# A change to a kernel

A Trainium2 kernel in Tile. Each change is traced through the code before it is run; then its result is given, and at the end why.

## The inputs

From the reference program:

~~~python
D_MODEL = 1024
BATCH = 1
SEQ = 256
DEPTH = 2
GRID_W = 64
N_META = 16
HEAD_DIM = 64
ATTN_HEADS = 8
ATTN_KV_HEADS = 2
ATTN_GROUP = ATTN_HEADS // ATTN_KV_HEADS
ATTN_WIDTH = ATTN_HEADS * HEAD_DIM
ATTN_KV_WIDTH = ATTN_KV_HEADS * HEAD_DIM
NA_HEADS = 8
NA_WIDTH = NA_HEADS * HEAD_DIM
NA_KH_MAX = 8
NA_KW = 16
Q_BLOCK = 128
ROPE_THETA = 10000.0
EPS = 1e-6
IN_SPLITS = (ATTN_WIDTH, ATTN_KV_WIDTH, ATTN_KV_WIDTH, ATTN_WIDTH,
             NA_WIDTH, NA_WIDTH, NA_WIDTH, NA_WIDTH, D_MODEL, D_MODEL)
IN_COLS = ATTN_WIDTH * 2 + ATTN_KV_WIDTH * 2 + NA_WIDTH * 4 + D_MODEL * 2
DEPTH_2 = 1
PLE_DIM = 256
D_FF = 2816
GLA_HEADS = 4
GLA_DK = 128
GLA_DV = 256
GLA_LOWRANK = 16
GLA_TAU = 16.0
GLA_CHUNK = 64
DSA_HEADS = 8
DSA_LATENT = 128
IDX_HEADS = 8
IDX_DIM = 64
TOPK_MAX = 256
REL_BUCKETS = 32
REL_MAX_DIST = 128
D_IN = sum(IN_SIZES)
_drawn_inputs = setup_inputs
def setup_inputs(seed=0):
    out = dict(first_inputs(seed))
    for name, value in second_inputs(seed + 1).items():
        if name != "x":
            out[name + "_2"] = value
    return out
def setup_inputs(seed=0):
    import zlib
    import numpy as np
    out = dict(_drawn_inputs(seed))
    spreads = {}
    factors = {'norm_g': 3.783,
     'q_norm_g': 8.0,
     'k_norm_g': 8.0,
     'na_rpb': 4.697,
     'gla_alpha_b_2': 4.781,
     'gla_out_norm_2': 3.929,
     'ckv_norm_2': 5.708,
     'ffn2_norm_2': 3.33,
     'ple_norm_2': 6.654}
    for name, (base, spread) in spreads.items():
        noise = np.random.default_rng([zlib.crc32(name.encode()), seed]).standard_normal(out[name].shape)
        drawn = base * np.exp(spread * noise) if base else spread * noise
        out[name] = __import__('jax').numpy.asarray(drawn.astype(out[name].dtype))
    for name, factor in factors.items():
        out[name] = (out[name] * factor).astype(out[name].dtype)
    return out
~~~

## The kernel

This version passes the check below. Parts that the changes do not touch are left out, as marked.

~~~python
from contextlib import ExitStack
from inspect import isgenerator
import numpy as np
import concourse.bass as bass
import concourse.tile as tile
from concourse import mybir
from concourse._compat import with_exitstack
F32 = mybir.dt.float32
F32R = mybir.dt.float32r
I32 = mybir.dt.int32
U8 = mybir.dt.uint8
AF = mybir.ActivationFunctionType
OP = mybir.AluOpType
AX = mybir.AxisListType
PSUM = bass.MemoryType.PSUM
# ... lines 16 to 19 left out
P = 128
# ... lines 21 to 37 left out
_W = {"c0": (("ident", 128), ("avg", 8)), "c1": (("cos", NT), ("sin", NT), ("winmask", 320)),
# ... lines 39 to 47 left out
def hybrid_kernel(ctx: ExitStack, tc: tile.TileContext, wst, xt, pt, gains, c0, c1, c2, lmaskc, alpha, relb, rpb, gfin, out):
    nc = tc.nc
    V, S, G, PE = nc.vector, nc.scalar, nc.gpsimd, nc.tensor
# ... lines 51 to 64 left out
        return ps.tile([P, 512], F32, tag=tag, name=nm(tag), bufs={"mm": 3, "at": 4, "st": 1}[tag])
    def view(ap, dims):
        return bass.AP(tensor=ap.tensor, offset=ap.offset, ap=[ap.ap[0]] + dims)
    def mm(o, l, r, start=True, stop=True):
        PE.matmul(o, l, r, start=start, stop=stop)
# ... lines 70 to 80 left out
    def split_hi(c, o=0, w=CH):
        if c < n_chunk:
            if o == 0:
                his[c] = room(c, "whi")
            s = slice(o * P, (o + w) * P)
            S.activation(his[c][:, s], raws[c][:, s], AF.Copy)
    def split_lo(c, o=0, w=CH):
        if c < n_chunk:
            if o == 0:
                los[c] = room(c, "wlo")
            s = slice(o * P, (o + w) * P)
# ... lines 92 to 111 left out
        pe.mode = mode
        return pe, *rest
    def flush(most=99):
        gs = []
        while pending and (pending[0][2] is None or pending[0][2]()) and most > 0:
# ... lines 117 to 121 left out
        while gs:
            gs = [g for g in gs if next(g, gs) is not gs]
# ... lines 124 to 130 left out
    def defer(f):
        if late[0] is None:
# ... lines 133 to 135 left out
    def tick(c=None):
        late[0] = []
        advance(True)
        if c is not None:
            split_hi(c)
        if c is not None and FIRST_C <= c < FIRST_C + 6:
# ... lines 142 to 145 left out
        else:
# ... lines 147 to 150 left out
            if c is not None:
# ... lines 152 to 156 left out
    def spawn(name, g):
        def run():
            yield from g
        s = (name, run())
        sides.append(s)
    def finish(*names):
        while any(n not in done for n in names) or pending:
            tick()
    def step(pe=None, p1=None, p2=None):
        for f in (pe, p1, p2):
            if f and f is pe and firsts[0] is not None:
                firsts[0].append((getattr(f, "mode", FULL), f))
            elif f:
                f()
            yield
    def rest(n=1):
        for _ in range(3 * n):
            yield
    def lane(events):
        for k in range(max(e[0] for e in events) + 1):
            gs = [step(*f()) for j, f in events if j == k]
            for _ in range(3):
                for g in gs:
                    next(g)
                yield
    def weights(n):
        c, o = divmod(pos[0], CH)
        assert o + n <= CH
        pos[0] += n
        s = slice(o * P, (o + n) * P)
        return his[c][:, s], los[c][:, s]
    def used():
        c, o = divmod(pos[0], CH)
        if o == 0:
            his.pop(c - 1), los.pop(c - 1)
            tick(c + AHEAD - 1)
    def proj(acts, n, evac, need=None, work=1):
        b = bank("mm")[:, :n]
        last = len(acts) - 1
        for k in range(last + 1):
            xh, xl = acts[k]
            wh, wl = weights(1)
            mm(b, wh, xh[:, :n], start=k == 0, stop=False)
            mm(b, wh, xl[:, :n], start=False, stop=False)
            mm(b, wl, xh[:, :n], start=False, stop=k == last)
            if k == last:
                pending.append([evac, b, need, work])
            used()
    def triple(b, hl, wts, i, first, last):
        t = slice(i * P, (i + 1) * P)
        mm(b, hl[0][:, t], wts[0], start=first, stop=False)
        mm(b, hl[1][:, t], wts[0], start=False, stop=False)
        mm(b, hl[0][:, t], wts[1], start=False, stop=last)
    def split(x, scale, n=NT, pool=None):
        if pool:
            hi, lo = til([P, n], "hid", 44, F32R, pool), til([P, n], "hid", 44, F32R, pool)
        else:
            hi, lo = act(n, F32R), act(n, F32R)
        split_into((hi, lo), x, scale)
        return hi, lo
    def split_into(hl, x, scale, soon=False):
        S.activation(hl[0], x, AF.Copy, scale=scale)
        def lo():
            V.scalar_tensor_tensor(hl[1], x, scale, hl[0].bitcast(F32), op0=OP.mult, op1=OP.subtract)
        if soon:
            lo()
        else:
            defer(lo)
    def rsqrt(m, w, tag, between=()):
        y, t = til([P, w], "ny" + tag, 2), til([P, w], "nt" + tag, 2)
        V.tensor_scalar(y.bitcast(I32), m.bitcast(I32), -0.5, float(0x5F3759DF), op0=OP.mult, op1=OP.add)
        between = list(between)
        for _ in range(3):
            V.tensor_tensor(t, y, m, op=OP.mult)
            V.scalar_tensor_tensor(t, t, -0.5, y, op0=OP.mult, op1=OP.mult)
            V.scalar_tensor_tensor(y, t, 1.5, y, op0=OP.add, op1=OP.mult)
            if between:
                between.pop(0)()
        return y
    def rsqrt1(m, mh, between=()):
        y, t = til([P, 1], "nyf", 2, pool=q4), til([P, 1], "ntf", 2, pool=q4)
        V.tensor_scalar(y.bitcast(I32), m.bitcast(I32), -0.5, float(0x5F3759DF), op0=OP.mult, op1=OP.add)
        for k in range(3):
            V.scalar_tensor_tensor(t, y, mh, y, op0=OP.mult, op1=OP.mult)
            V.scalar_tensor_tensor(y, t, 1.5, y, op0=OP.add, op1=OP.mult)
            if k == 1:
# ... lines 243 to 251 stand in the diff
            self.xs, self.hl, self.accs, self.rb = [], [], [], None
        def add(self, x):
            self.parts(x)
            self.squares(self.k - 1)
        def parts(self, x):
            self.xs.append(x)
            g = self.g[:, self.k:self.k + 1]
            self.hl.append(split(x[:, :self.n], g, self.n))
            self.k += 1
        def squares(self, k):
            for i, g in enumerate((1.0,) if self.inner is None else (1.0, self.inner[:, k:k + 1])):
                sq = act(self.n) if k else til([P, NT], "sqacc", 2)[:, :self.n]
                S.activation(sq, self.xs[k][:, :self.n], AF.Square, scale=g)
                if k:
                    defer(lambda i=i, sq=sq: V.tensor_tensor(self.accs[i], self.accs[i], sq, op=OP.add))
                else:
# ... lines 268 to 274 stand in the diff
            v = til([P, 4], "nv", 2)
            def pe():
                G.memset(v, 1.0)
                for j, acc in enumerate(self.accs):
                    for i in range(nt):
                        w = min(P, n - i * P)
                        mm(b[:w, 4 * j + i:4 * j + i + 1], acc[:, i * P:i * P + w], one_x)
            def p1():
                V.tensor_scalar(v[:, :2], b[:, :2], EPS, None, op0=OP.add)
                if nt == 3:
                    V.tensor_scalar(v[:n - 256, 2:3], b[:n - 256, 2:3], EPS, None, op0=OP.add)
                self.v = v
                self.rc = rsqrt(v, 4, "v")
                if self.inner is not None:
                    self.outer = self.rc
                    u = til([P, 4], "nu")
                    V.reciprocal(u[:, :2], v[:, :2])
                    V.tensor_tensor(u[:, :2], u[:, :2], b[:, 4:6], op=OP.mult)
                    V.tensor_scalar(u[:, :2], u[:, :2], EPS, None, op0=OP.add)
                    self.rc = til([P, 4], "nrc")
                    V.tensor_tensor(self.rc[:, :2], self.outer[:, :2], rsqrt(u[:, :2], 2, "u"), op=OP.mult)
            yield from step(pe, p1)
            if not bc:
                return
# ... lines 299 to 307 stand in the diff
                if self.inner is not None:
                    self.orb = act(n)
                    S.activation(self.orb, bb[:, 256:256 + n], AF.Copy)
                self.rb = rb
            yield from step(pe, p1)
    def silu2(b, rb, n):
        z, t = act(n), act(n)
        V.tensor_tensor(z, b, rb, op=OP.mult)
        S.activation(t, z, AF.Tanh, scale=0.5)
        defer(lambda: V.scalar_tensor_tensor(t, t, 1.0, z, op0=OP.add, op1=OP.mult))
        return t
    def gate(b, rb, n, t=None):
        t = act(n) if t is None else t
        V.tensor_tensor(t, b, rb, op=OP.mult)
        S.activation(t, t, AF.Tanh, scale=0.5)
        return t
    cns = {}
    def load_consts(c, src, pool, w=None):
        t = til([P, C_OFF[c]], c, pool=pool)
        w = w or C_OFF[c]
        nc.sync.dma_start(t[:, :w], src[:, :w])
        for n, w in _W[c]:
            cns[n] = t[:, C_OFF[n][0]:C_OFF[n][0] + w]
    b1 = ctx.enter_context(ExitStack())
    q1 = b1.enter_context(tc.tile_pool(name="q1", bufs=1))
    gn = sb.tile([P, N_GAIN], F32, name="gn")
    til([P, 40], "pad0")
    xs = [act() for _ in range(8)]
    pieces = [(k * FIRST // CH, k * FIRST % CH, FIRST) for k in range(8)]
    S.dma_start(gn, gains)
    for k in range(8):
        nc.sync.dma_start(xs[k], xt[:, k, :])
        load(*pieces[k])
    zero, zb = act(), bank("st")
    V.memset(zero, 0.0)
    S.activation(act(1), zero[:, :1], AF.Copy)
    for _ in range(N_WARM):
        mm(zb[:, :NT], zero[:, :P], zero)
    til([P, 16], "pad1")
    norm = Norm(gn[:, G_NORM:], NT)
    for k, x in enumerate(xs):
        norm.parts(x)
        split_hi(*pieces[k])
        split_lo(*pieces[k])
        if k == 1:
            load_consts("c0", c0, sb)
            load_consts("c1", c1, q1, 2 * NT)
        if k == 3:
            nc.sync.dma_start(cns["winmask"], c1[:, 2 * NT:])
        if k > 4:
            norm.squares(k - 5)
    ptt = sb.tile([P, 2, NR], F32, tag="ptt", name="ptt")
    nc.sync.dma_start(ptt, pt)
    ident, avg = cns["ident"], cns["avg"]
    one_x, half_h, one_128, one_256, eps_x = avg[:, 0:1], avg[:, 1:3], avg[:, 3:4], avg[:, 4:5], avg[:, 5:7]
    def group(evacs):
        bs = [bank("at")[:, :NT] for _ in evacs]
        for k, (xh, xl) in enumerate(norm.hl):
            for b in bs:
                wh, wl = weights(1)
                mm(b, wh, xh, start=k == 0, stop=False)
                mm(b, wh, xl, start=False, stop=False)
                mm(b, wl, xh, start=False, stop=k == 7)
        c = pos[0] // CH
        for i in range(c):
            his.pop(i), los.pop(i)
        for o in (0, 4):
            split_hi(c, o, 4)
            split_lo(c, o, 4)
        for k in range(3, 8):
            norm.squares(k)
        split_hi(c + 1)
        split_lo(c + 1)
        pending.extend([e, b, None, 2] for e, b in zip(evacs, bs))
        held = pending[2:]
        del pending[2:]
        tick(c + 2)
        pending.extend(held)
    RW = 8 * 4 * 79
    pitch = RW + 32
    rows = []
    for l in range(2):
        t = dr.tile([P, pitch], F32, name=f"rows{l}")
        rows.append(t)
# ... lines 392 to 400 left out
    def load_rows(l):
        for qr in range(4):
            nc.sync.dma_start(bass.AP(tensor=rows[l].tensor, offset=rows[l].offset + 32 * qr * (pitch - 1),
# ... lines 404 to 407 left out
    def load_bias(l, bl):
        if l == 0:
            yield from load_rows(0)
        for c in range(2):
            t = til([P, 8, 176], "bias", 2, pool=q1)
            bl.append(t)
            for kr in range(4):
                nc.sync.dma_start(t[:, :, 40 * kr:40 * kr + 40],
                                  bass.AP(tensor=rows[l].tensor, offset=rows[l].offset + kr * 79 + 39 - 8 * c,
# ... lines 417 to 423 left out
    def softmax2(srcs, scales, outs, eng=None):
# ... lines 425 to 428 left out
        def p2():
            n = len(srcs)
            V.reciprocal(su[:, 2:2 + n], su[:, 0:n])
            if eng is None:
                for i, o in enumerate(outs):
                    V.tensor_scalar(o, o, su[:, 2 + i:3 + i], None, op0=OP.mult)
        if eng is S:
# ... lines 436 to 440 left out
    def layer(norm, l, nxt):
# ... lines 442 to 467 left out
        spawn(f"bias{l}", load_bias(l, bias))
        def stats():
            if l == 0:
                yield from rest()
                G.tensor_copy(accm, view(norm.accs[0][:, NR:NT], [[0, 8], [1, NM]]))
            yield from norm.stats()
        spawn(f"stats{l}", stats())
# ... lines 475 to 501 left out
        def side_a():
# ... lines 503 to 523 left out
            v, rc = norm.v, norm.rc
            def p1():
# ... lines 526 to 528 left out
                V.scalar_tensor_tensor(hm[:NM, 20:22], v[:NM, 2:3].to_broadcast([NM, 2]), EPS, st[:NM, 20:22],
                                       op0=OP.mult, op1=OP.add)
                if meta_q:
                    for kv in range(2):
                        s = slice(64 * kv, 64 * kv + 64)
# ... lines 534 to 541 left out
            kvs = [(slice(64 * kv, 64 * kv + 64), slice(NM * (1 - kv), NM * (1 - kv) + NT)) for kv in range(2)]
            def pe():
                hr = st8["hr"]
                bcast([hb[:, i] for i in range(3)], kb_)
                for i in range(3):
                    w = min(P, NT - i * P)
                    PE.transpose(bv[:w, i * P:i * P + P], st8["vraw"][:, i * P:i * P + w], ident)
            def p1():
                V.tensor_tensor(kT[:, NM:], st8["kr"], kb_[:, :NT], op=OP.mult)
                G.tensor_copy(kT[:, :NM], kT[:, NR + NM:])
                for i in range(3):
                    w = min(P, NT - i * P)
                    S.activation(va[:w, i], bv[:w, i * P:i * P + P], AF.Copy, scale=rc[:w, i:i + 1])
# ... lines 555 to 576 left out
            def meta_turn():
                b = bank("at")
                pt = pts["m"] = til([P, 3, P], "pmt", pool=q1)
                def pe():
                    for i in range(3):
                        w = min(P, NT - i * P)
                        PE.transpose(b[:w, i * P:(i + 1) * P], prs["m"][:, i * P:i * P + w], ident)
# ... lines 584 to 595 left out
            def turn(g):
# ... lines 597 to 600 left out
                q = slice(i * P, (i + 1) * P)
                def pe():
                    for j, o in enumerate((0, P, 304, 304 + P)):
                        PE.transpose(b[:, j * P:(j + 1) * P], pr[:, o:o + P], ident)
                    PE.transpose(b3[:48, :P], pr[:, NR:304], ident)
# ... lines 606 to 637 left out
        spawn(f"a{l}", side_a())
# ... lines 639 to 655 left out
        def parts(b, w):
            PE.transpose(b[:, :P], w[:, :P], ident)
            PE.transpose(b[:, P:256], w[:, 240:], ident)
            PE.transpose(b[:112, 256:384], w[:, P:240], ident)
# ... lines 660 to 684 left out
        def ev_qb(b):
# ... lines 686 to 692 left out
            if meta_q:
                for h in range(2):
                    s = slice(64 * h, 64 * h + 64)
# ... lines 696 to 698 left out
        spawn(f"vt{l}", vt_side())
# ... lines 700 to 703 left out
        def side_b():
# ... lines 705 to 717 left out
            def meta_turn():
                b = bank("at")
                pt = pts["m"] = til([P, P], "pmb", pool=q1)
                return (lambda: PE.transpose(b[:NM, :P], prs["m"], ident),
                        lambda: V.tensor_copy(pt[32:48], b[:NM, :P]))
            def scores(g):
# ... lines 724 to 727 left out
                w = slice(192 * c, 192 * c + 176)
                def pe():
                    for h, b in enumerate(bs):
                        s = slice(64 * h, 64 * h + 64)
# ... lines 732 to 740 left out
            def turn(g):
                b = bank("at")
                def pe():
                    parts(b, prb[g % NPB])
                def p1():
                    pt = pts[g] = ptb[g % 3]
                    S.activation(pt[:, :256], b[:, :256], AF.Copy)
                    for c in range(2):
                        k = slice(64 * c, 64 * c + 48)
                        V.tensor_copy(pt[k, (2 + c) * P:(3 + c) * P], b[k, 256:384])
                    if meta_q:
                        G.tensor_copy(pt[32:48, 4 * P:], pts["m"][32:48, NM * g:NM * g + NM])
                return pe, p1
            def outputs(t):
                o = bank("at")
                halves = [(slice(64 * h, 64 * h + 64), pts.pop(2 * t + h)) for h in range(2)]
                def pe():
                    for s, pt in halves:
                        mm(o[s, :n], vws[t][:112, 2, s], pt[:112, 2 * P:2 * P + n], stop=False)
                    for c in range(2):
                        for s, pt in halves:
                            mm(o[s, c * P:(c + 1) * P], vws[t][:, c, s], pt[:, c * P:(c + 1) * P], start=False, stop=c == 1)
                def p1():
                    oz = act(n)
                    nat = [[64, 4], [32, 2], [1, 32]]
                    V.tensor_tensor(view(oz, nat), view(o, [[32, 4], [128, 2], [1, 32]]), view(szb[t], nat), op=OP.mult)
                    if meta_q:
                        V.tensor_tensor(oz[:, NR:], o[:, NR:NT], szb[t][:, NR:], op=OP.mult)
                    ob.append(split(oz, 0.5, n))
                return tiled(COLS, pe, p1)
            ev = [(1 + 2 * g, lambda g=g: scores(g)) for g in range(8)]
            ev += [((10, 14, 17, 21)[t], lambda t=t: outputs(t)) for t in range(4)]
            ev += [(6 + 2 * g, lambda g=g: turn(g)) for g in range(8)]
            if meta_q:
                ev += [(0, meta_scores), (4, meta_turn)]
            yield from lane(ev)
        spawn(f"b{l}", side_b())
        for z in (sza, szb):
            for _ in range(4):
                proj(hl, n, lambda b, z=z: z.append(silu2(b, norm.rb[:, :n], n)))
        ga, gb, mix = [], [], []
        def gates(lst, k):
            for _ in range(k):
                proj(hl, n, lambda b: lst.append(gate(b, norm.rb[:, :n], n, til([P, NT], "gate", 16, pool=q1)[:, :n])))
        gates(ga, 8)
        gates(gb, 3)
        finish(f"a{l}")
        for j in range(8):
            def ev(b, j=j):
                V.scalar_tensor_tensor(ga[j], ga[j], 1.0, b, op0=OP.add, op1=OP.mult)
            proj(oa, n, ev)
        finish(f"b{l}")
        for j in range(8):
            def ev(b, j=j):
                V.scalar_tensor_tensor(gb[j], gb[j], 1.0, b, op0=OP.add, op1=OP.mult)
                yield
                V.tensor_tensor(ga[j], ga[j], gb[j], op=OP.add)
                yield
                mix.append((act(n, F32R), act(n, F32R)))
                if j == 7:
                    yield
                split_into(mix[-1], ga[j], 0.5, j > 5)
            proj(ob, n, ev)
            if j in (1, 3, 5):
                gates(gb, (0, 1, 0, 2, 0, 2)[j])
        finish()
        for j in range(8):
            def ev(b, j=j):
                x = act(n)
                V.tensor_tensor(x, b, norm.xs[j][:, :n], op=OP.add)
                nxt.add(x)
            proj(mix, n, ev)
        finish()
    nxt = Norm(gn[:, G_NORM + 8:], NT)
    layer(norm, 0, nxt)
    g2 = sb.tile([P, 8], F32, name="g2")
    G.tensor_tensor(g2, gn[:, G_FIN1:G_FIN1 + 8], gn[:, G_FFN1:G_FFN1 + 8], op=OP.mult)
    norm, nxt = nxt, Norm(g2, NR, gn[:, G_FIN1:])
    phl = [split(ptt[:, k], 0.5, NR) for k in range(2)]
    layer(norm, 1, nxt)
# ... lines 821 to 827 stand in the diff
                V.scalar_tensor_tensor(x, norm.xs[k], gn[:, G_FIN1 + k:G_FIN1 + k + 1], norm.orb,
                                       op0=OP.mult, op1=OP.mult)
                norm.xs[k] = x
            yield from step(None, None, p2)
    spawn("fin1", normed())
    def ffn(norm, nxt, pad=0):
        hl = norm.hl
        fs = ExitStack()
        q2 = fs.enter_context(tc.tile_pool(name=nm("q2"), bufs=1))
        if pad:
            til([P, pad], "padf", pool=q2)
        hid, zs = [], []
        def ev_g(b):
            z = act(NR)
            V.tensor_tensor(z, b, norm.rb, op=OP.mult)
            S.activation(z, z, AF.Silu)
            zs.append(z)
        def ev_u(b):
            z = zs.pop(0)
            V.tensor_tensor(z, b, z, op=OP.mult)
            hid.append(split(z, 0.5, NR, q2))
        for j in range(22):
            proj(hl, NR, ev_g, norm.ready)
            proj(hl, NR, ev_u)
        for j in range(8):
            def ev(b, j=j):
                x = act(NR)
                V.tensor_tensor(x, b, norm.rb, op=OP.mult)
                V.tensor_tensor(x, x, norm.xs[j], op=OP.add)
                nxt.add(x)
            proj(hid, NR, ev)
        finish()
        fs.close()
    ffn(norm, nxt, 32)
    norm, nxt = nxt, Norm(gn[:, G_FFN2:], NR)
    def mixer(norm, nxt):
        hl = norm.hl
        es = ExitStack()
        q3 = es.enter_context(tc.tile_pool(name="q3", bufs=1))
        ctxv = {}
        def small(shape, tag, bufs=1):
            return til(shape, tag, bufs, pool=q3)
        def big(dt=F32):
            return til([P, 4 * NR], "big", 10, dt, q3)
        spawn("mstats", norm.stats())
        load_consts("c2", c2, q3)
        tri, causal = cns["tri"], cns["causal"]
        al = small([P, 512], "al")
        G.memset(al, 0.0)
        nc.sync.dma_start(al[64:81], alpha)
        rel = small([32, 8], "rel")
        nc.sync.dma_start(rel, relb)
        lf = act(6 * 32)
        nc.sync.dma_start(lf, lmaskc.rearrange("p l t -> p (l t)"))
        lmask = til([P, 6, 32], "lmask", dt=U8, pool=q3)
        small([P, 40], "padm")
        toe = [big() for _ in range(2)]
        def toeplitz():
            b = bank("at")
            tb = small([8, 512], "tb")
            def pe():
                mm(b[:8], rel, cns["onehot"][:32])
            tb1 = dr.tile([8, 512], F32, name="tb1")
            def p1():
                V.tensor_copy(tb, b[:8])
                nc.sync.dma_start(tb1, tb)
                G.tensor_copy(lmask.rearrange("p l t -> p (l t)"), lf)
            yield from step(pe, p1)
            yield from rest(2)
            for i in range(2):
                nc.sync.dma_start(toe[i].rearrange("p (h s) -> p h s", h=4),
                                  bass.AP(tensor=tb1.tensor, offset=tb1.offset + 2048 * i + 129,
                                          ap=[[1, P], [512, 4], [1, NR]]))
                yield from step()
        ik, gal = act(NR), act(NR)
        iw = small([P, 2, 8], "iw")
        sc = small([P, 384], "sc")
        halves = ((0, slice(0, P)), (1, slice(P, 384)))
        def ev_misc(b):
            rb = norm.rb
# ... lines 908 to 915 left out
        def decays():
            st = bank("st")
            for i in range(2):
                b = bank("at")
                def pe():
                    if i == 0:
                        for j in range(2):
                            PE.transpose(st[:, j * P:(j + 1) * P], gal[:, j * P:(j + 1) * P], ident)
                    mm(b, gal[:, i * P:(i + 1) * P], al)
                def p1():
                    if i == 0:
                        V.scalar_tensor_tensor(iw, view(st[:, 96:], [[P, 2], [1, 8]]), 8.0 ** -0.5,
                                               view(norm.rc[:, 0:2], [[1, 2], [0, 8]]), op0=OP.mult, op1=OP.mult)
                    w = slice(i * 512, (i + 1) * 512)
# ... lines 930 to 955 left out
        def index():
            for t in range(4):
                while len(iqs) <= t:
                    yield from step()
                for i, w in halves:
# ... lines 961 to 963 left out
                    def pe():
                        for h, b in enumerate(bs):
                            s = slice(64 * h, 64 * h + 64)
# ... lines 967 to 993 left out
        def latent():
# ... lines 995 to 1004 left out
            bb = bank("st")
            def pe():
                bcast([ctxv["cr"][:, i:i + 1].to_broadcast([P, P]) for i in range(2)], bb)
            def p1():
                V.scalar_tensor_tensor(ckT, craw, gn[:, G_CKV:G_CKV + 1], bb[:, :NR], op0=OP.mult, op1=OP.mult)
# ... lines 1010 to 1012 left out
            def pe():
                for i in range(2):
                    PE.transpose(b[:, i * P:(i + 1) * P], ckT[:, i * P:(i + 1) * P], ident)
# ... lines 1016 to 1020 left out
        def levels():
# ... lines 1022 to 1057 left out
            def decay(m):
                nb = 4 * NR // (2 * m)
                bv, ev = [x.rearrange("p (n s m) -> p n s m", s=2, m=m) for x in (bd, e)]
                ref = bv[:, :, 0, m - 1:m].to_broadcast([P, nb, m])
# ... lines 1062 to 1089 left out
        def dsa():
            prs, pts, nrm = {}, {}, {}
            def scores(h):
                dq, am = dqs[h], ctxv["am"]
                th = view(toe[h // 4][:, (h % 4 + 1) * NR - 1:], [[-1, NR]])
                b = bank("at")
                lg = small([P, 384], "lgd", 2)
                mx = small([P, 4], "mxd", 6)
                pr = prs[h] = [act(P), act(NR)]
                def pe():
                    mm(b[:, :P], dq[:, :P], ckT[:, :P])
                    mm(b[:, P:384], dq[:, P:], ckT)
                f1, p2, nrm[h] = softmax2([lg[:, w] for _, w in halves], ([-1.0, -1.0], [mx[:, 0:1], mx[:, 1:2]]), pr, S)
                def p1():
                    for i, w in halves:
                        V.scalar_tensor_tensor(lg[:, w], b[:, w], s128[:, i:i + 1], th[:, P:] if i == 0 else th,
                                               op0=OP.mult, op1=OP.subtract)
                        V.tensor_tensor_reduce(lg[:, w], lg[:, w], am[:, w], 1.0, -TAKEN, OP.add, OP.min, mx[:, i:i + 1])
                    f1()
                return pe, p1, p2
            def turn(h):
                b = bank("at")
                pr = prs.pop(h)
                def pe():
                    PE.transpose(b[:, :P], pr[0], ident)
                    PE.transpose(b[:, P:256], pr[1][:, :P], ident)
                    PE.transpose(b[:, 256:384], pr[1][:, P:], ident)
                def p1():
                    pt = pts[h] = small([P, 384], "ptd", 2)
                    S.activation(pt, b[:, :384], AF.Copy)
                return pe, p1
            def outputs(h):
                b = bank("at")
                pt = pts.pop(h)
                def pe():
                    mm(b[:, :NR], ckN[:, 0], pt[:, :NR], stop=False)
                    mm(b[:, P:NR], ckN[:, 1], pt[:, NR:], start=False)
                return pe, lambda: od.append(split(b[:, :NR], 1.0, NR))
            ev = [(2 * h, lambda h=h: scores(h)) for h in range(8)]
            ev += [(1 + 2 * h, lambda h=h: (None, nrm.pop(h))) for h in range(8)]
            ev += [(5 + 2 * h, lambda h=h: outputs(h)) for h in range(8)]
            ev += [(3 + 2 * h, lambda h=h: turn(h)) for h in range(8)]
            yield from lane(ev)
        og = []
        def decayed():
            gos = [big() for _ in range(2)]
            his_, los_ = [big(F32R) for _ in range(2)], [big(F32R) for _ in range(2)]
            sqs = []
            def outputs(h):
                b = bank("at")
                o = gos[h // 2][:, (h % 2) * 512:(h % 2 + 1) * 512]
                def pe():
                    for d in range(2):
                        s = slice(h * 256 + d * P, h * 256 + (d + 1) * P)
                        c = b[:, d * NR:(d + 1) * NR]
                        mm(c, gv[0][:, s], sT[:, h, 0:2].rearrange("p a t -> p (a t)"), stop=False)
                        mm(c[:, P:], gv[1][:, s], sT[:, h, 2], start=False)
                def p1():
                    sq = small([P, 512], "gsq")
                    a = act(NR)
                    S.activation(o, b, AF.Copy)
                    S.activation(sq, b, AF.Square)
                    V.tensor_tensor(a, sq[:, :NR], sq[:, NR:], op=OP.add)
                    sqs.append(a)
                return pe, p1
            gm = small([P, 8], "gm")
            stb = []
            def stats(h):
                if h == 0:
                    stb.append(bank("st"))
                b = stb[0]
                def pe():
                    for i in range(2):
                        mm(b[:, 4 * i + h:4 * i + h + 1], sqs[h][:, i * P:(i + 1) * P], one_256)
                def p1():
                    V.scalar_tensor_tensor(gm.rearrange("p (i h) -> p i h", i=2), view(norm.v[:, :2], [[1, 2], [0, 4]]),
                                           EPS * 128.0, b[:, :8].rearrange("p (i h) -> p i h", i=2),
                                           op0=OP.mult, op1=OP.add)
                    ctxv["gr"] = rsqrt(gm, 8, "g")
                return pe, p1 if h == 3 else None
            def scaled(h):
# ... lines 1171 to 1177 stand in the diff
                    V.scalar_tensor_tensor(o, o, gn[:, G_GLA + j:G_GLA + j + 1], b[:, :NR], op0=OP.mult, op1=OP.mult)
                    V.tensor_tensor(o, o, sgr[j], op=OP.mult)
                    og.append([x[j // 4][:, (j % 4) * NR:(j % 4 + 1) * NR] for x in (his_, los_)])
                    split_into(og[j], o, 0.5)
                return pe, lambda: p(0), lambda: p(1)
            ev = [(h, lambda h=h: outputs(h)) for h in range(4)]
            ev += [(h + 2, lambda h=h: stats(h)) for h in range(4)]
            ev += [(7 + 2 * h, lambda h=h: scaled(h)) for h in range(4)]
            yield from lane(ev)
        for t in range(4):
            proj(hl, NR, ev_iq)
        V.tensor_tensor(r2, norm.rc[:, :2], norm.rc[:, :2], op=OP.mult)
        V.tensor_scalar(s128, norm.rc[:, :2], -(128.0 ** -0.5), None, op0=OP.mult)
        proj(hl, NR, ev_dkv)
        proj(hl, NR, ev_misc)
        spawn("decays", decays())
        spawn("index", index())
        for h in range(4):
            proj(hl, NR, ev_copy(gk, h))
        spawn("latent", latent())
        for h in range(4):
            proj(hl, NR, ev_copy(gq, h))
        spawn("toe", toeplitz())
        finish("decays")
        def gla():
            yield from levels()
            yield from decayed()
        spawn("gla", gla())
        for cg in range(2):
            bs = [bank("mm") for _ in range(2)]
            for k in range(0, 8, 2):
                wts = [weights(4) for _ in range(2)]
                for i in range(2):
                    for j in range(2):
                        triple(bs[i], hl[k + j], wts[j], i, k + j == 0, k + j == 7)
                    if k == 6:
                        S.activation(gv[i][:, cg * 512:(cg + 1) * 512], bs[i], AF.Copy, scale=r2[:, i:i + 1])
                used()
        def ev_dq(b):
            dq = act(NR)
            S.activation(dq, b, AF.Copy)
            dqs.append(dq)
        for j in range(8):
            proj(hl, NR, ev_dq)
            if j == 1:
                finish("index", "latent", "toe")
                spawn("dsa", dsa())
        for _ in range(8):
            proj(hl, NR, lambda b: sgr.append(silu2(b, norm.rb, NR)))
        gs, m2s = [], []
        for j in range(8):
            proj(hl, NR, lambda b: gs.append(gate(b, norm.rb, NR, small([P, NR], "gs", 8))))
        g1, mix = [], []
        for j in range(8):
            proj(hl, NR, lambda b: g1.append(gate(b, norm.rb, NR)))
        finish("dsa")
        for j in range(8):
            def ev(b, j=j):
                V.scalar_tensor_tensor(gs[j], gs[j], 1.0, b, op0=OP.add, op1=OP.mult)
                m2s.append(gs[j])
            proj(od, NR, ev)
        finish("gla")
        for j in range(8):
            def ev(b, j=j):
                V.scalar_tensor_tensor(g1[j], g1[j], 1.0, b, op0=OP.add, op1=OP.mult)
                V.tensor_tensor(g1[j], g1[j], m2s[j], op=OP.add)
                mix.append(split(g1[j], 0.5, NR))
            proj(og, NR, ev)
        finish()
        for j in range(8):
            def ev(b, j=j):
                x = act(NR)
                V.tensor_tensor(x, b, norm.xs[j], op=OP.add)
                nxt.add(x)
            proj(mix, NR, ev)
        finish()
# ... lines 1254 to 1260 stand in the diff
    til([P, 32], "pad2")
    ffn(norm, nxt, 16)
    norm = nxt
    turned = [[bank("at") for _ in range(2)] for _ in range(2)]
    hr = til([P, 2], "hr", pool=q4)
    def turn():
        yield from rest()
        for j in range(8):
            def pe():
                for i in range(2):
                    PE.transpose(turned[i][j // 4][:, j % 4 * P:(j % 4 + 1) * P], norm.xs[j][:, i * P:(i + 1) * P],
                                 ident)
            if j % 4 == 3:
                yield from step(pe)
            else:
                pe()
    def plestats():
        yield from norm.stats(bc=False)
        V.tensor_scalar(hr, norm.rc[:, :2], 0.5, None, op0=OP.mult)
    spawn("plestats", plestats())
    spawn("turn", turn())
    su, sv = til([P, 6], "fsu", pool=q4), til([P, 2], "fsv", pool=q4)
    svh = til([P, 2], "fsvh", pool=q4)
    os_ = [til([P, 1024], "fo", 2, pool=q4) for _ in range(2)]
    def finals(wp, i, c, o, w):
        b = bank("mm")[:, :w]
        for k in range(2):
            triple(b, phl[k], [x[:, k * w:(k + 1) * w] for x in wp], i, k == 0, k == 1)
        t = os_[i][:, o:o + w]
        yield
        V.scalar_tensor_tensor(t, t, 1.0, b, op0=OP.add, op1=OP.mult)
        yield
        V.tensor_tensor(t, t, turned[i][o // 512][:, o % 512:o % 512 + w], op=OP.add)
        S.activation(til([P, 512], "fsq", 2, pool=q4)[:, :w], t, AF.Square, scale=1.0 / 32,
                     accum_out=su[:, 2 * c + i:2 * c + i + 1])
        yield
        (G if c == 2 and i else V).tensor_tensor(t, t, gf[:, o:o + w], op=OP.mult)
        yield
    assert pos[0] == MOVED
    for c, (o, w) in enumerate(PLE_CUT):
        bs = [bank("mm")[:, :w] for _ in range(2)]
        if c < 2:
            d = CH * P // w
            for k in range(0, 8, d):
                wts = [weights(w // P) for _ in range(d)]
                for i in range(2):
                    for j in range(d):
                        triple(bs[i], norm.hl[k + j], wts[j], i, k + j == 0, k + j == 7)
                used()
            if c == 0:
                finish("plestats", "turn")
            for i in range(2):
                S.activation(os_[i][:, o:o + w], bs[i], AF.Tanh, scale=hr[:, i:i + 1])
            wp = weights(2 * w // P)
            fs = [finals(wp, i, c, o, w) for i in range(2)]
            for n in (1, 2):
                for f in fs:
                    for _ in range(n):
                        next(f)
            used()
            for f in fs:
                next(f)
        else:
            V.scalar_tensor_tensor(sv, su[:, :2], EPS, su[:, 2:4], op0=OP.add, op1=OP.add)
            V.tensor_scalar(svh, sv, -0.5, None, op0=OP.mult)
            wts = [weights(w // P) for _ in range(8)]
            wp = weights(2 * w // P)
            fs = [finals(wp, i, c, o, w) for i in range(2)]
            for i in range(2):
                for k in range(8):
                    triple(bs[i], norm.hl[k], wts[k], i, k == 0, k == 7)
                S.activation(os_[i][:, o:o + w], bs[i], AF.Tanh, scale=hr[:, i:i + 1])
                next(fs[i])
                if i == 0:
                    next(fs[0]), next(fs[0])
            for i in range(2):
                next(fs[i])
                v, vh = til([P, 1], "fv", 2), til([P, 1], "fvh", 2, pool=q4)
                V.tensor_tensor(v, sv[:, i:i + 1], su[:, 4 + i:5 + i], op=OP.add)
                V.scalar_tensor_tensor(vh, su[:, 4 + i:5 + i], -0.5, svh[:, i:i + 1], op0=OP.mult, op1=OP.add)
                r = rsqrt1(v, vh, () if i else [lambda: next(fs[1])] * 2)
                t = slice(i * P, (i + 1) * P)
# ... lines 1343 to 1403 left out
def _gains(a):
    cols = [a["norm_g"][0], a["norm_g"][1], a["final_norm_g"], a["ffn1_norm_2"][0], a["mix_norm_2"][0],
            a["ffn2_norm_2"][0], a["ple_norm_2"][0], a["final_norm_2"], a["gla_out_norm_2"][0], a["ckv_norm_2"][0]]
    out = [c.reshape(-1, P).T for c in cols]
# ... lines 1408 to 1417 left out
def _consts():
    f = np.float32
    c = {"ident": np.eye(P, dtype=f)}
    t = np.arange(NR)
    row = np.concatenate([t // 64, np.zeros(NM)]).astype(f)
# ... lines 1423 to 1483 left out
~~~

## The check

Each version is built for the chip and then run in the instruction-level simulator with its race detector on. The run must end, and the outputs must be finite and agree with the reference within bounds. A version can fail by a data race, a semaphore race, a deadlock, NaN or inf, wrong values, a read of memory that it has not written, or a refusal by the build. The simulator fills memory that was never written with NaN and refuses most reads of bytes that still belong to an earlier tile. Tile gives a tile its slot at its first write; tiles of one tag take their slots in the order in which the code first writes them, while other ready work may be reordered; a deadlock over slots is found when the kernel is built.

## Change 1, to the kernel above

~~~diff
--- before.py
+++ after.py
@@ -243,9 +243,14 @@
                 for f in between:
                     f()
         return y
-    def bcast(cols, b):
+    def bcast(cols, b, rows=False):
         for i, c in enumerate(cols):
-            PE.transpose(b[:, i * P:(i + 1) * P], c, ident)
+            o = b[:, i * P:(i + 1) * P]
+            if rows and i == len(cols) - 1:
+                mm(o[:, :64], c, ident[:, :64])
+                mm(o[:, 64:], c[64:], ident[64:, 64:])
+            else:
+                PE.transpose(o, c, ident)
     class Norm:
         def __init__(self, gcol, n, inner=None):
             self.g, self.n, self.k, self.inner = gcol, n, 0, inner
@@ -268,7 +273,7 @@
                     self.accs.append(sq)
         def ready(self):
             return self.rb is not None
-        def stats(self, slack=1, bc=True):
+        def stats(self, slack=1, bc=True, rows=False):
             n = self.n
             nt = (n + P - 1) // P
             b = bank("st")
@@ -299,9 +304,10 @@
             yield from rest(slack)
             bb = bank("st")
             def pe():
-                bcast([self.rc[:, i:i + 1].to_broadcast([P, P]) for i in range(nt)], bb)
+                bcast([self.rc[:, i:i + 1].to_broadcast([P, P]) for i in range(nt)], bb,
+                      rows and self.inner is None)
                 if self.inner is not None:
-                    bcast([self.outer[:, i:i + 1].to_broadcast([P, P]) for i in range(nt)], bb[:, 256:])
+                    bcast([self.outer[:, i:i + 1].to_broadcast([P, P]) for i in range(nt)], bb[:, 256:], rows)
             def p1():
                 rb = til([P, NT], "rb", 2)[:, :n]
                 S.activation(rb, bb[:, :n], AF.Copy)
@@ -821,7 +827,7 @@
     b1.close()
     norm, nxt = nxt, Norm(gn[:, G_MIX:], NR)
     def normed():
-        yield from norm.stats()
+        yield from norm.stats(rows=True)
         for k in range(8):
             def p2(k=k):
                 x = act(NR)
@@ -1171,7 +1177,7 @@
                 b = bank("st")
                 def pe():
                     g = ctxv["gr"]
-                    bcast([g[:, i:i + 1].to_broadcast([P, P]) for i in (h, 4 + h)], b)
+                    bcast([g[:, i:i + 1].to_broadcast([P, P]) for i in (h, 4 + h)], b, h == 3)
                 def p(d):
                     j = 2 * h + d
                     o = gos[j // 4][:, (j % 4) * NR:(j % 4 + 1) * NR]
@@ -1254,7 +1260,7 @@
         es.close()
     mixer(norm, nxt)
     norm, nxt = nxt, Norm(gn[:, G_PLE:], NR)
-    spawn("fstats", norm.stats())
+    spawn("fstats", norm.stats(rows=True))
     q4 = ctx.enter_context(tc.tile_pool(name="q4", bufs=1))
     gf = q4.tile([P, 1024], F32, name="gf")
     nc.sync.dma_start(gf, bass.AP(tensor=gfin.tensor, offset=gfin.offset, ap=[[0, P], [1, 1024]]))
~~~

### Trace

1. The hunks, in order.
- `bcast`: gains `rows`; with it set, the last column's `PE.transpose` becomes two matmuls into the same 128 columns `o` of the bank: `mm(o[:, :64], c, ident[:, :64])` and `mm(o[:, 64:], c[64:], ident[64:, 64:])`.
- `stats`: gains the argument `rows=False`.
- `pe` of the second step in `stats`: passes `rows and self.inner is None` to the first `bcast` (into `bb`, tag "st") and `rows` to the second (into `bb[:, 256:]`).
- `normed`: `stats(rows=True)` on the norm built as `Norm(g2, NR, gn[:, G_FIN1:])`.
- `scaled(h)`: passes `h == 3`, bank tag "st".
- "fstats": `stats(rows=True)` on the norm built as `Norm(gn[:, G_FFN2:], NR)`.
No tile, tag or explicit semaphore is added.

2. Shapes and values. `c` is a [128, 1] column broadcast to [128, 128], so c[k, m] = r[k]. The old transpose gives o[m, k] = r[k].
- First matmul: lhsT = `c` (K = 128, M = 128), rhs = `ident[:, :64]` (K = 128, N = 64). out[m, n] = sum over k of r[k]·ident[k, n] = r[n], for n in 0..63.
- Second matmul: lhsT = `c[64:]` (K = 64, partitions 64..127, M = 128), rhs = `ident[64:, 64:]`, a 64×64 identity. out[m, n] = r[64 + n].
Together they give the old result, provided all 128 values r[k] are finite, since the first matmul multiplies rows 64..127 by zero.

3. Where the new pair runs. `softmax`-side slices such as `b[:, :NR]` beside `pt[:, NR:]` of width 128 in a 384-wide tile give NR = 256, so nt = 2.
- `normed`: `inner` is set, so the first `bcast` keeps both transposes (columns 0..127, 128..255). The second does i = 0 as a transpose into 256..383 and i = 1 as matmuls into 384..447 and 448..511. The bank has 512 columns; the last write ends at its edge.
- "fstats": `inner` is None; i = 0 transposes into 0..127, the matmuls write 128..191 and 192..255.
- `scaled(3)`: columns 3 and 7 of `gr`; the same column ranges as in "fstats". For h = 0, 1, 2 the flag is False and nothing changes.
- `bcast([hb[:, i] ...], kb_)` and the call in `latent` use the default.
Every range lies inside one bank.

4. Is each `c` written on all 128 partitions? With nt = 2, `V.tensor_scalar(v[:, :2], b[:, :2], EPS, ...)` covers all partitions, and `G.memset(v, 1.0)` covers the rest. `self.rc = rsqrt(v, 4, "v")` is full, and `self.outer = self.rc`. `ctxv["gr"] = rsqrt(gm, 8, "g")` is [128, 8], with `gm` written whole at h = 3 of `stats`. The bytes read are those the transposes already read, and they are finite.

5. Do the written-bits spoil the bank? `mm` defaults to `start=True, stop=True`, so each matmul clears the bits of the bank and overwrites its own columns. The Trainium skill, "PSUM — Partial Sum Buffer", states that the first-matmul flag clears bits and leaves data. The earlier transposed columns therefore survive, and nothing accumulates into `bb` afterwards. The readers `S.activation(rb, bb[:, :n], AF.Copy)`, the `self.orb` copy from `bb[:, 256:256 + n]` and `b[:, :NR]` in `p(d)` find every column written.

6. Operand legality. Both operands are in SBUF and fp32, the output is fp32 PSUM. In the second matmul lhsT and rhs both start at partition 64, and the output starts at partition 0. The Trainium skill, "TensorE: Matmul & The Clock Gate", requires the tile position to match the operands' start partitions at 0, 32, 64 or 96; row 64, column 0 qualifies. A step-0 free dimension as a TensorE input was accepted for the transpose, which the same page describes as a matmul with a mode set. Whether the builder treats it alike as `lhsT` of a plain fp32 matmul is not stated, so a small chance of refusal remains.

7. The sharp question: two TensorE writes into one bank at different row positions. The first matmul sits at row 0 with K = 128; the second sits at row 64 with K = 64. Both write all four quadrants of the same bank, in disjoint columns, back to back on the queue. Tile gives two TensorE instructions queue order only, which fails across row tiles. The measured rule in the PSUM notes is narrower: the collision arises between different row tiles of one tiling mode. Concurrency comes from the two instructions occupying disjoint row groups of the array.
- The first matmul reads partitions 0..127, so it holds all four row groups. It is the full 128×128 mode, not a row tile.
- The second holds row groups 2 and 3, which the first also holds.
The pair is not two row tiles of one mode, and the row groups overlap. Had the first been written `c[:64], ident[:64, :64]`, it would be tile (0, 0) beside tile (64, 0) in one bank, the colliding case. The printed line uses the whole `c`, and that closes the question for the pair itself.

8. Neighbours on TensorE. Before the pair stands a full 128-row transpose into the same bank, also on all row groups. After it, the risk is a K = 64 matmul at row 0 into the same physical bank.
- `normed`: the following work is `proj` in `ffn`, full-size matmuls into "mm" banks. The next "st" user is "mstats", full-row, after the slot's release.
- "fstats": the same pattern, followed by `plestats`, whose matmuls contract over 128 partitions.
- `scaled(3)`: this is the last "st" user in the mixer; the printed matmuls of `dsa` and `proj` are full-row into "at" and "mm" banks. Row-tiled matmuls in `index` finish before `dsa` starts and use other banks.
Tag "st" has `bufs` 1, so each later tile writes only after the ScalarE or VectorE readers of `bb` release it, and those readers depend on the second matmul.

9. Tiling-mode bookkeeping. The kernel marks some `pe` functions with `tiled(COLS, ...)` and `pe.mode`; the new `pe` keeps `FULL`. The lines that consume the mode are left out. The printed `step` only collects the mode beside `f` in `firsts[0]`, and it changes no dependency on the data.

10. Cross-engine order and slots. Tile tracks the readers of `bb` against all its writers, the two new ones included. No slot is requested earlier or held longer, so no new cycle over "st" arises. Precision: each output is one product r·1 plus zeros in an fp32 matmul, the type already used by `mm(..., acc[...], one_x)`.

11. Weighing. Values, coverage, bits and slots all close. The riskiest new access is `mm(o[:, 64:], c[64:], ident[64:, 64:])`, a row-64 tile into a bank just written by TensorE. It is closed by `mm(o[:, :64], c, ident[:, :64])`, which is full height and shares its row groups. The remaining possibilities, in order, are a race detector that flags the mixed-mode pair as a bank conflict, then a refusal of the broadcast `lhsT`. Neither follows from the printed lines. The forecast is a pass.

Verdict before the run: it passes the check (chance of passing: 72 in 100).

### Result

The version passed the check. It also gave the right result on a Trainium2 chip.

## Why change 1 passed

A near version failed with a data race:

~~~text
PsumBankConflict: PSUM bank conflict (core 0): PE WRITE(st_1146_5920) and the earlier PE WRITE(st_1146_5920) both use PSUM bank 0, partitions 0-31, and nothing orders them: the earlier instruction is PE instruction #3238 and engine PE is only synchronized with PE instructions through #3186. PSUM collision: two Tensor Engine matmuls from different row tiles (stationary operands at SBUF partitions 0 and 64, tiling mode 64x128) write the same PSUM bank quadrant (partitions 0-127 and 0-127) without ordering. The PE array runs different row tiles of one tiling mode concurrently; on trn2 this is NRT error 1004 (PSUM_COLLISION) at 4 or more fp32 columns per matmul and silently wrong sums at 1-2 col [cut]
~~~

From that version to this one:

~~~diff
--- before.py
+++ after.py
@@ -248,6 +248,6 @@
             o = b[:, i * P:(i + 1) * P]
             if rows and i == len(cols) - 1:
-                for s in (slice(0, 64), slice(64, P)):
-                    mm(o, c[s], ident[s], start=s.start == 0, stop=s.start > 0)
+                mm(o[:, :64], c, ident[:, :64])
+                mm(o[:, 64:], c[64:], ident[64:, 64:])
             else:
                 PE.transpose(o, c, ident)
~~~

The weak place is the second matmul in `bcast`, `mm(o[:, 64:], c[64:], ident[64:, 64:])`. It is a 64-row tile at SBUF partition 64, issued directly after another TensorE write into the same "st" bank, on partitions 0-127.

The deciding rule comes from the Trainium skill, "PSUM — Partial Sum Buffer", and the message agrees with it: different row tiles of one tiling mode run concurrently and collide when they write one bank quadrant without ordering.

The near version's loop issues `mm(o, c[s], ident[s], ...)` for `slice(0, 64)` and `slice(64, P)`. Both have K = 64 and both write all of `o`. That matches the message: stationary operands at partitions 0 and 64, mode 64x128, one tile `st_1146_5920`. The earlier write is #3238, and PE is synchronized only through #3186. These two loop trips are the pair, since the diff changes nothing else and the fault is gone; the message does not name which call of `bcast` it was.

The passing line `mm(o[:, :64], c, ident[:, :64])` uses all 128 rows of `c`. It is therefore not a 64x128 tile, and the bank receives a single half-height write with no partner at row 0. The split into disjoint columns is not the protection, since the rule goes by bank and quadrant; that variant was not run. For a mixed-mode pair, the correct chip result is the evidence.

The trace in hindsight. Step 7 decided it: the whole `c` makes the first matmul full height, and the near version's failure shows that two 64-row tiles at rows 0 and 64 collide in one bank, though there both wrote all of `o`, not the disjoint columns that step 7 named. The column ranges of step 3 recount correctly (384..447 and 448..511; 128..191 and 192..255). The result settles both open doubts: the builder accepts the broadcast `lhsT`, and the detector does not flag the mixed-mode pair. Step 8 rested on left-out lines for the banks of `index` ("use other banks") and for "the last "st" user in the mixer". Step 9 rested on left-out lines and said so.

To carry over. When a change adds a matmul whose operands cover fewer than 128 partitions, list the other TensorE writes into that PSUM bank with their start partition and K. Two tiles of the same tiling mode at different rows in one bank quadrant collide when they write it without ordering, and queue order does not separate them.
